# A change to a kernel

A Trainium2 kernel in raw Bass. Each change is traced through the code before it is run; then its result is given, and at the end why.

## The inputs

From the reference program:

~~~python
D_MODEL = 1024
BATCH = 1
SEQ = 512
DEPTH = 2
GRID_W = 64
CTX_LEN = 256
D_MIX = D_MODEL
D_RWKV = D_MIX // 4
RWKV_HEAD_DIM = 64
RWKV_HEADS = D_RWKV // RWKV_HEAD_DIM
DECAY_LORA = 64
ICL_LORA = 64
D_CONV = D_MIX // 4
CONV_WIDTH = 3
D_ATTN = D_MIX // 2
DIFF_HEAD_DIM = 64
DIFF_V_DIM = 2 * DIFF_HEAD_DIM
DIFF_HEADS = D_ATTN // DIFF_V_DIM
Q_BLOCK = 128
ROPE_THETA = 10000.0
ROPE_AXIS_DIM = DIFF_HEAD_DIM // 2
NORM_EPS = 1e-6
RWKV_GN_EPS = 64e-5
IN_SPLITS = (D_RWKV, D_RWKV, D_RWKV, DECAY_LORA, DECAY_LORA, ICL_LORA, ICL_LORA, D_RWKV,
             D_CONV, D_CONV, D_CONV, D_CONV,
             D_ATTN, D_ATTN, D_ATTN, D_ATTN)
D_IN = 4 * D_RWKV + 2 * DECAY_LORA + 2 * ICL_LORA + 4 * D_CONV + 4 * D_ATTN
CHUNK = 64
N_LEFT_CHUNKS = 8
BAND = (N_LEFT_CHUNKS + 1) * CHUNK
HEAD_DIM = 64
N_HEADS_A = 8
N_HEADS_B = 8
A_W = N_HEADS_A * HEAD_DIM
B_W = N_HEADS_B * HEAD_DIM
MIX_W = A_W + B_W
REL_CLIP = 256
LRU_WIDTH = D_MODEL
LRU_BLOCKS = 4
CONV_WIDTH_2 = 4
def setup_inputs(seed=0):
    out = dict(first_inputs(seed))
    for name, value in second_inputs(seed + 1).items():
        if name != "x":
            out[name + "_2"] = value
    return out
def setup_inputs(seed=0):
    import zlib
    import numpy as np
    out = dict(_drawn_inputs(seed))
    spreads = {}
    factors = {'rwkv_w_up': 5.761,
     'rwkv_ln_g': 3.906,
     'rwkv_ln_b': 30.235,
     'diff_subln_g': 2.734,
     'rg_b_a_2': 58.555,
     'rg_b_i_2': 27.394}
    for name, (base, spread) in spreads.items():
        noise = np.random.default_rng([zlib.crc32(name.encode()), seed]).standard_normal(out[name].shape)
        drawn = base * np.exp(spread * noise) if base else spread * noise
        out[name] = __import__('jax').numpy.asarray(drawn.astype(out[name].dtype))
    for name, factor in factors.items():
        out[name] = (out[name] * factor).astype(out[name].dtype)
    return out
~~~

## The kernel

This version passes the check below. Parts that the changes do not touch are left out, as marked.

~~~python
import itertools
import math
from contextlib import ExitStack
import numpy as np
import concourse.bass as bass
from concourse import mybir
ALU = mybir.AluOpType
ACT = mybir.ActivationFunctionType
AXX = mybir.AxisListType.X
F32 = mybir.dt.float32
F32R = mybir.dt.float32r
P = 128
D = 1024
NB = D // P
SEQ, CTX = 512, 256
TOK = SEQ + CTX
NT = TOK // P
DEPTH = 2
CH = 64
# ... lines 20 to 39 left out
def constant_columns():
    cols, parts = {}, []
    def put(name, a):
        cols[name] = (sum(p.shape[1] for p in parts), a.shape[1])
        parts.append(a.astype(np.float32))
# ... lines 45 to 52 left out
    for d in range(2):
        before = t[:, None] < s[None, :] if d == 0 else t[:, None] > s[None, :]
# ... lines 55 to 62 left out
    put("reset", np.tile(np.arange(TOK // CH * (CH + 1)) % (CH + 1) != 0, (P, 1)))
# ... lines 64 to 74 left out
def build_program(nc, t, out):
    with ExitStack() as ctx:
# ... lines 77 to 94 left out
        VC = place("VC", [P, 3, P])
# ... lines 96 to 100 left out
        mix = place("mix", [P, NB, TOK])
# ... lines 102 to 117 left out
        ident, headones, ones, ident2, pick = cc("ident"), cc("headones"), cc("ones"), cc("ident2"), cc("pick")
        PW = [ctx.enter_context(nc.psum_tensor(f"PW{i}", [P, 1024], F32)) for i in range(4)]
        def bank(i):
            return PW[i // 2][:, (i % 2) * 512:(i % 2) * 512 + 512]
# ... lines 122 to 127 left out
        class Signal:
            def __init__(self, name, total):
                self.sem, self.base = S(name), totals.get(name, 0)
                totals[name] = self.base + total
# ... lines 132 to 135 left out
        def add_stage(name, body, iters, ntok, rhs, outs):
            st = dict(name=name, body=body, iters=iters, ntok=ntok, rhs=rhs, outs=outs, U=len(body), no=len(outs))
# ... lines 138 to 151 left out
        def turns(st):
            n, lo = st["iters"], 1 if st["g0"] == 0 or "ready" in st or "ramp" in st or "first" in st else 0
# ... lines 154 to 168 left out
        def sp_stage(sp, st):
            def do(i, last):
                for u, (v, k0, kb, c0, cstep, o, first, fin) in enumerate(st["body"]):
                    g = i * st["U"] + (st["g0"] + u)
                    wait_pos(sp, S("w_split"), g - 1)
                    sp.dma_start(wraw[:, u % 2, 0:kb, :], v[:, k0:k0 + kb, bass.ds(i * cstep + c0, P)]) \
                        .then_inc(S(f"w_landed{u % 2}"), 16)
            run_turns(sp, st, do)
# ... lines 177 to 190 left out
        def split_and_evac(eng, which, part, st):
            def do(i, last):
                for u, desc in enumerate(st["body"]):
# ... lines 194 to 196 left out
                    if nxt is not None and not ("ramp" in st and isinstance(i, int) and i == 0 and u == 0):
                        part(eng, i, st, u + 1, nxt)
# ... lines 199 to 210 left out
        def pe_ramp(pe, st, ramp, accs, rhs, n):
            pe.wait_ge(S("w_split"), st["g0"] + 2)
            for k in range(8):
                if k == 7:
                    ramp.pe_sum(pe, 7)
                pe.wait_ge(*ramp.ready(k))
# ... lines 217 to 226 left out
        def pe_stage(pe, st):
            def do(i, last):
                if "ramp" in st and isinstance(i, int) and i == 0:
                    for _ in pe_ramp(pe, st, st["ramp"], [PW[o][:, 0:st["ntok"]] for o in range(2)], st["rhs"], st["ntok"]):
                        pass
                    return
                for u, (v, k0, kb, c0, cstep, o, first, fin) in enumerate(st["body"]):
# ... lines 234 to 241 left out
                    for s0, s1 in SEGS[st["ntok"]]:
                        acc = PW[o % 2][:, s0:s1]
                        for k in range(kb):
                            if "ready" in st and isinstance(i, int) and i == 0 and u == 0 and s0 == 0:
                                pe.wait_ge(*st["ready"](k))
# ... lines 247 to 252 left out
        class Dense:
            def __init__(self, name, units, rhs, ready=None):
                self.units, self.rhs, self.ready = units, rhs, ready
                self.ramp = sum(len(u["segs"]) for u in units[:2]) if ready else 0
# ... lines 257 to 282 left out
            def pe_ramp(self, e):
                rhi, rlo = self.rhs
                e.wait_ge(S("w_split"), self.st["g0"] + 2)
                for k in range(8):
                    e.wait_ge(*self.ready(k))
# ... lines 288 to 297 left out
                for _ in range(self.chunks(0) + self.chunks(1) - 8):
# ... lines 299 to 302 left out
            def sp(self, sp):
                sp_stage(sp, self.st)
            def pe(self, e):
                rhi, rlo = self.rhs
                g0 = self.st["g0"]
                if self.ready:
# ... lines 309 to 336 left out
            def act(self, a):
                for i, (u, j, s0, s1, last) in enumerate(self.segs):
                    for c in range(len(self.ks(i))):
                        if c == 0 and i:
                            self.evac(a, i - 1)
                        if c == 1 and j == 0 and not (self.ready and u == 0):
# ... lines 343 to 348 left out
            def dve(self, v):
                for i, (u, j, s0, s1, last) in enumerate(self.segs):
                    for c in range(len(self.ks(i))):
                        if c == 2 and j == 0 and not (self.ready and u == 0):
                            nxt = self.body[u + 1] if u + 1 < len(self.body) else self.st["next"]
# ... lines 354 to 359 stand in the diff
        def to(dest, func=ACT.Copy, ntok=None):
            def ev(eng, i, o, acc):
                n = acc.shape[1]
                d = dest[:, bass.ds(i * 2 + o, 1), 0:n].rearrange("p a n -> p (a n)")
# ... lines 364 to 383 left out
        assert all(CONST_AT[n_][0] < NEARLY for n_ in ("ident", "ones", "pick"))
# ... lines 385 to 396 left out
        def sp_rows(sp):
            def rows(i, at, ap, n):
                sp.dma_start(VR[at:at + n, i, :], ap).then_inc(S("vec_rows"), 16)
# ... lines 400 to 421 left out
            for n, key in (("mix_pre", "norm_mix_pre_2"), ("mix_post", "norm_mix_post_2"),
                           ("ffn_pre", "norm_ffn_pre_2"), ("ffn_post", "norm_ffn_post_2")):
                rows(2, b[n], t[key].rearrange("l (k p) -> (l k) p", p=P), 16)
            for l in range(DEPTH):
                sp.dma_start(lamb[:, l, :], t["diff_lambda"][l].rearrange("a b -> (a b)").unsqueeze(0)
                              .to_broadcast([P, 256])).then_inc(S("lam_rows"), 16)
        N_ROWS = 16 * (12 * DEPTH + 9)
        def sp_inputs(sp):
            for dst, src in ((const[:, 0:NEARLY], t["const"][:, 0:NEARLY]),
                             (crow[0:8, :], t["c"][0].rearrange("(k p) -> k p", p=P)),
                             (crow[8:16, :], t["c_ctx"].rearrange("(k p) -> k p", p=P))):
                sp.dma_start(dst, src).then_inc(S("first_inputs"), 16)
            for T in range(NT):
                src = t["x"][0, T * P:(T + 1) * P, :] if T < 4 else t["ctx"][0, (T - 4) * P:(T - 3) * P, :]
                sp.dma_start(xtok[:, T, :], src).then_inc(S(f"x_landed{T}"), 16)
            sp_rows(sp)
# ... lines 438 to 463 left out
        def pe_inputs(pe):
            pe.wait_ge(S("first_inputs"), 48)
            pe.transpose(bank(6)[:, 496:512], crow[0:16, :], ident[0:16, 0:16]).then_inc(S("c_cols"), 1)
            for r in range(2 * NT):
# ... lines 468 to 475 left out
                if r == 2 * NT - 3:
                    pe.wait_ge(S("vec_rows"), N_ROWS)
                    for i, n in ((0, LROWS), (1, LROWS), (2, B2ROWS)):
                        ins = pe.transpose(bank(6)[:, i * P:i * P + n], VR[0:n, i, :], ident[0:n, 0:n])
# ... lines 480 to 518 left out
        def dve_inputs(dve):
# ... lines 520 to 532 left out
            for T in range(NT):
# ... lines 534 to 536 left out
                if T < 2:
                    dve.tensor_copy(diag[:, T, 0, :], ident)
                dve.tensor_scalar(diag[:, T % 2, 1, :], ident, xroot[:, T:T + 1], None, ALU.mult) \
# ... lines 540 to 571 left out
        def dve_lambdas(dve):
# ... lines 573 to 582 left out
            E, A, Q, R, Z = (ltmp[:, i, :] for i in range(5))
# ... lines 584 to 654 left out
        def stream_phase(*sts, before=(), pe=None, dve=None, act=None):
            for what in ("ready", "first"):
                if before and what in before[-1]:
                    sts[0][what] = before[-1][what]
            def engine(which, stage, after):
                def run(e):
                    for part in before:
                        if which in part:
                            part[which](e)
                    for st in sts:
                        stage(e, st)
# ... lines 666 to 672 stand in the diff
            a.activation(work, sums, ACT.Ln, scale=1.0 / count, bias=eps)
            a.drain()
            return a.activation(dst, work, ACT.Exp, scale=-0.5)
        def squares_beside(name, m, place_at, make_stage):
            ring = place_at(f"msq_{name}", [P, 2, TOK], 0)
            total = place_at(f"msum_{name}", [P, TOK], 6 * K1)
# ... lines 679 to 687 left out
            def add(eng, i, o):
                w = st["ntok"]
                eng.wait_ge(S(f"evac_done{o % 2}"), i + (st["o0"] // 2 + 1))
                eng.tensor_tensor(total[:, 0:w], total[:, 0:w], ring[:, o, 0:w], ALU.add)
                eng.drain().then_inc(added.sem, 1)
            st["after"] = add
            def zero(v):
                v.memset(total[:], 0.0)
# ... lines 696 to 698 left out
            return st, total, dict(dve=zero, act=table)
# ... lines 700 to 703 left out
        def post_norm(name, m, total, ntok, gcol):
            segs = SEGS[ntok]
            _, root, rstd, tmp = norm_buffers("post" + name)
            summed, rooted, xnew = (Signal(f"post_{n_}", c) for n_, c in (("summed", 1), ("rooted", 1), ("x", NB)))
            def act(a):
                a.wait_ge(summed.sem, summed.at(1))
                inverse_root(a, rstd[:, 0:ntok], root[:, 0:ntok], PW[2][:, 0:ntok], D, epsc[:, 0:1]) \
                    .then_inc(rooted.sem, 1)
            def pe(e):
# ... lines 713 to 718 stand in the diff
                    for s, (s0, s1) in enumerate(segs):
                        v.scalar_tensor_tensor(out=tmp[:, b % 2, s0:s1], in0=m[:, b, s0:s1], scalar=gcol(b, s),
                                               in1=rstd[:, s0:s1], op0=ALU.mult, op1=ALU.mult)
                    if b:
# ... lines 723 to 728 left out
            return dict(pe=pe, act=act, dve=dve, xnew=xnew)
        def pre_norm(name, ntok, gcol, shift, xnew=None, into=None):
# ... lines 731 to 752 left out
                    ins.then_inc(rounded.sem, 1)
            def pe(e):
                for b in range(NB):
                    e.wait_ge(made.sem, made.at(b + 1))
# ... lines 757 to 762 stand in the diff
                    for s, (s0, s1) in enumerate(segs):
                        ins = v.scalar_tensor_tensor(out=to_lo[:, b, s0:s1], in0=tmp[:, b % 2, s0:s1], scalar=shift(b, s),
                                                     in1=to_hi[:, b, s0:s1].bitcast(F32), op0=ALU.add, op1=ALU.subtract)
# ... lines 766 to 777 left out
            return dict(pe=pe, act=act, dve=dve, ready=lambda k: (low_done.sem, low_done.at(k + 1)))
        class Ramp:
            def __init__(self, name, m, total, gpost, gpre, into):
                self.m, self.total, self.gpost, self.gpre, self.into = m, total, gpost, gpre, into
# ... lines 782 to 788 left out
                     ("pre_summed", NB), ("pre_rounded", NB), ("pre_low", NB), ("pre_rooted", 1)))
            def ready(self, k):
                return self.low.sem, self.low.at(k + 1)
            def halves(self, ap):
# ... lines 793 to 798 stand in the diff
                 .then_inc(self.summed.sem, 1)
            def act(self, a, st):
                a.wait_ge(self.summed1.sem, self.summed1.at(1))
                inverse_root(a, self.root1, self.work, self.halves(PW[2][:, 0:SEQ]), D, epsc[:, 0:1]).then_inc(self.rooted1.sem, 1)
# ... lines 803 to 833 left out
        def split_mix(ntok):
            hr, low_done = Signal("mix_rounded", NB), Signal("mix_low", NB)
            def act(a):
                for b in range(NB):
                    a.activation(hhi[:, b, 0:ntok], mix[:, b, 0:ntok], ACT.Copy).then_inc(hr.sem, 1)
            def dve(v):
                for b in range(NB):
                    v.wait_ge(hr.sem, hr.at(b + 1))
                    v.tensor_tensor(hlo[:, b, 0:ntok], mix[:, b, 0:ntok], hhi[:, b, 0:ntok].bitcast(F32),
                                    ALU.subtract).then_inc(low_done.sem, 1)
            return dict(act=act, dve=dve, ready=lambda k: (low_done.sem, low_done.at(k + 1)))
        def conv_mixer(l, full, before, late=None):
# ... lines 846 to 850 left out
            def put(j, func):
                return lambda a, s0, s1, acc: a.activation(cb[:, j, s0:s1], acc, func)
            units = [dict(w=kview(t["w_in"][l]), k0=0, kb=8, col=C_CONV + P * j, segs=SEGS[n],
                          evac=put(j, ACT.Silu if j >= 6 else ACT.Copy)) for hp in range(2) for j in (2 + hp, 4 + hp, hp, 6 + hp)]
            dense = Dense(f"conv{l}", units, (hhi, hlo), ready=before[-1]["ready"])
# ... lines 856 to 873 left out
            def dve_gated(v, hp):
                evacuated(v, 4 * hp + 2)
                v.tensor_tensor(y[:, 0:n], y[:, 0:n], cb[:, hp, 0:n], ALU.mult)
                v.drain()
                evacuated(v, 4 * hp + 3)
                v.tensor_tensor(mix[:, 2 + hp, 0:n], y[:, 0:n], cb[:, 6 + hp, 0:n], ALU.mult)
                v.drain()
            order = []
            for i in range(8):
                for c in range(dense.chunks(i)):
                    order.append(("unit", i))
                    if i in (2, 6) and c == 3:
                        order.append(("conv", i // 4))
                    if i == 4 and c == 3:
                        order.append(("gated", 0))
# ... lines 889 to 894 left out
            order.append(("unit", 8))
            if late:
                order.append(("turned", MFIRST + 7))
            order.append(("gated", 1))
            def pe_program(e):
                for part in before:
                    part["pe"](e)
                units_ = dense.pe(e)
                for name, i in order:
                    if name == "unit":
# ... lines 905 to 909 left out
            def act_program(a):
                for part in before:
                    part["act"](a)
                    if part is before[0] and not late:
                        hi_part(a, 0, dense.st, 1, dense.body[1])
                units_ = dense.act(a)
                for name, i in order:
                    if name == "unit":
# ... lines 918 to 920 left out
            def dve_program(v):
                if not late:
                    lo_part(v, 0, dense.st, 1, dense.body[1])
                for part in before:
                    part["dve"](v)
                units_ = dense.dve(v)
                for name, i in order:
                    if name == "unit":
# ... lines 929 to 931 left out
                    elif name == "gated":
                        dve_gated(v, i)
# ... lines 934 to 938 left out
            def sp_program(sp):
                for part in before:
                    if "sp" in part:
                        part["sp"](sp)
                dense.sp(sp)
            phase(f"conv{l}", sp=sp_program, pe=pe_program, act=act_program, dve=dve_program,
                  **({"pool": pool_inputs} if late else {}))
        def attention(l, full):
# ... lines 947 to 963 left out
            def put(dest, h):
                return lambda a, s0, s1, acc: a.activation(dest[:, h, s0:s1], acc, ACT.Copy)
            def ringed(dest, h, sig, count):
                def ev(a, s0, s1, acc):
                    if h >= 2 and s0 == 0:
                        a.wait_ge(sig.sem, sig.at(count))
# ... lines 970 to 979 left out
            for h in range(4):
                for j, (dest, c0, m) in enumerate(((q, C_AQ, n), (k, C_AK, TOK), (vch, C_AV, TOK))):
                    ev = ringed(dest, h, *((sc_, 2 * HS * (h - 1)), (sc_, 2 * HS * (h - 1)), (vt, 2 * (h - 1)))[j])
                    units.append(dict(w=w, k0=0, kb=8, col=c0 + P * h, segs=SEGS[m], evac=ev))
            for h in range(4):
                units.append(dict(w=w, k0=0, kb=8, col=C_AZ + P * h, segs=SEGS[n], evac=put(z, h)))
# ... lines 986 to 1009 left out
            def part(i, half):
                nk = keys(i)[1]
                return (range(0, min(4, nk)), range(4, nk))[half]
            def pe_turn(e, i, half):
                kts = part(i, half)
# ... lines 1015 to 1047 left out
            def pe_sums(e, h, is_ctx):
# ... lines 1049 to 1051 left out
                e.matmul(bank(7)[:, 0:w], ones, osb[:, 1, 0:w], start=True, stop=True).then_inc(osum.sem, 1)
# ... lines 1053 to 1139 left out
            for h in range(4):
                nxt = range(3 * (h + 1), 3 * (h + 2)) if h < 3 else range(12, 16)
                total = sum(dense.chunks(u) for u in nxt)
# ... lines 1143 to 1170 left out
            def pe_program(e):
# ... lines 1172 to 1186 left out
            def act_program(a):
# ... lines 1188 to 1206 left out
            def dve_program(v):
# ... lines 1208 to 1222 left out
            silu, gated = Signal("attn_silu", 4), Signal("attn_gated", 1)
# ... lines 1224 to 1227 left out
            def dve_gate(v):
# ... lines 1229 to 1231 left out
                v.drain().then_inc(gated.sem, 1)
            return dict(act=act_gate, dve=dve_gate, done=(gated.sem, gated.at(1)))
        def rwkv(l, full, gates):
# ... lines 1235 to 1273 left out
            def put(dest, o, func=ACT.Copy):
                def ev(a, s0, s1, acc):
                    if dest is lora and o == 0 and s0 == 0:
                        a.wait_ge(*gates["done"])
                    return a.activation(dest[:, o, s0:s1], acc, func)
                return ev
# ... lines 1280 to 1403 left out
            def engine(e, units_, jobs, first=None):
                if first:
                    first(e)
                for u in range(len(stream_units)):
                    for c in range(dense.chunks(u)):
                        next(units_, None)
                        for what, *args in jobs.get((u, c), ()):
                            what(e, *args)
                next(units_, None)
# ... lines 1413 to 1430 left out
            def count(name, n):
                return Signal(f"rw_{name}", n * NBATCH)
            decays, r_decays, ends, AR_made, BK_made = (count(n_, 2) for n_ in ("decays", "r_decays", "ends", "AR", "BK"))
            Lb, Lk, turned_ab, turned_kw = (count(n_, 1) for n_ in ("Lb", "Lk", "turned_ab", "turned_kw"))
            mb, mk, unit, xt, ab_out, kw_out = (count(n_, m_) for n_, m_ in (
# ... lines 1436 to 1469 left out
            def pe_p1(e, j, lv, d):
                if lv == 0:
                    wait(e, unit, 1, j, 1)
# ... lines 1473 to 1504 left out
            def pe_scores(e, j, i):
# ... lines 1506 to 1516 left out
                ins.then_inc((Lb, Lk)[i].sem, 1)
            def pe_turned(e, j, i):
# ... lines 1519 to 1531 left out
                for d in range(2):
                    for hp in range(2):
                        ins = e.transpose(bank(d)[:, 256 + hp * P:256 + (hp + 1) * P], BK[:, d, hp, 2 + i, :], ident)
# ... lines 1535 to 1559 left out
            def pe_own(e, j, step):
# ... lines 1561 to 1566 left out
                for hp, what, four in steps_of(step):
                    if what and not has_y(j):
                        continue
                    for part in range(2):
                        for d, pi, e_ in four:
                            re, rp, dh = half(e_), half(pi), 4 * d + 2 * hp + e_
                            vv = vtok[rp, T[d], (2 * hp + e_) * CH:(2 * hp + e_ + 1) * CH]
                            if what == 0:
                                l_, r_ = ((MBj[rp, dh, 2, :], AWj[rp, dh, 0, :]), (MKj[rp, dh, 0, :], vv))[part]
                            else:
                                l_, r_ = ((AWj[rp, dh, 0, :], MBj[rp, dh, 1, :]), (vv, MKj[rp, dh, 1, :]))[part]
                            ins = e.matmul(own_at(d, hp, pi, re, what), l_, r_, start=step + hp + what + part == 0,
                                           stop=step + hp + part == 3 and what == int(has_y(j)))
# ... lines 1580 to 1646 left out
            def keys_and_queries(g, j, d):
                s = tiles(j)[d]
                A, R = AR[:, d, :, 0, :], AR[:, d, :, R_of(j), :]
# ... lines 1650 to 1671 left out
            def dve_mask(v, j, i, e_):
                M = (MB, MK)[i][j % 2]
                wait(v, (Lb, Lk)[i], 1, j, 1)
# ... lines 1675 to 1677 left out
            def dve_unit(v, j):
                v.drain()
                L = MB[j % 2][:, :, 0, :]
                v.tensor_tensor(L, L, ident2.unsqueeze(1).to_broadcast([P, 8, CH]), ALU.add).then_inc(unit.sem, 1)
# ... lines 1682 to 1726 left out
            def dve_y(v, j, added):
                if added is y_own:
                    wait(v, own_out, 1, j, 1)
                if has_y(j):
                    for d in range(2):
                        s = tiles(j)[d]
                        y = mix[:, 0:2, s].rearrange("p h (i b) -> p h i b", i=2)
# ... lines 1734 to 1736 left out
            def slot(s):
                b, a = s - 1, s + 1
                for name, j, lv, d in (
# ... lines 1740 to 1742 left out
                        ("p23", s, 2, 0), ("y_own", b, 0, 0), ("ends", a, 0, 0), ("p23", s, 2, 1), ("p1", s, 3, 0), ("Lb", a, 0, 0),
                        ("mask_b", a, 0, 0), ("p1", s, 3, 1), ("mask_b", a, 1, 0), ("decayed", b, 0, 0), ("p23", s, 3, 0),
                        ("p23", s, 3, 1), ("p1", s, 4, 0), ("Lk", a, 0, 0), ("mask_k", a, 0, 0), ("p1", s, 4, 1),
                        ("chain", b, 0, 0), ("mask_k", a, 1, 0), ("state", b, 0, 0), ("p23", s, 4, 0), ("p23", s, 4, 1),
                        ("decayed", b, 1, 0), ("ab", a, 0, 0), ("p1", s, 5, 0), ("p1", s, 5, 1), ("unit", a, 0, 0),
                        ("ab_out", a, 0, 0), ("chain", b, 1, 0), ("state", b, 1, 0), ("y", b, 0, 0), ("p23", s, 5, 0),
                        ("p23", s, 5, 1), ("decays", a + 1, 0, 0), ("kw", a, 0, 0), ("r_decays", a + 1, 0, 0), ("kw_out", a, 0, 0)):
                    if 0 <= j < NBATCH:
# ... lines 1751 to 1756 stand in the diff
                    elif name == "p23":
                        pe_p23(e, j, lv, d)
                    elif name == "xa":
                        pe_xa(e, j)
# ... lines 1761 to 1763 left out
                        pe_own(e, j, lv)
                    elif name == "chain":
                        pe_chain(e, j, lv)
                    elif name in ("Lb", "Lk"):
# ... lines 1768 to 1773 stand in the diff
                for name, j, lv, d in program:
                    if name == "p23":
                        act_X(a, j, lv, d)
                    elif name == "xa_out":
# ... lines 1778 to 1791 left out
            def dve_scan(v):
# ... lines 1793 to 1795 left out
                for name, j, lv, d in program:
# ... lines 1797 to 1804 left out
                    elif name == "unit":
# ... lines 1806 to 1823 left out
            phase("rwkv chunks", pe=pe_scan, act=act_scan, dve=dve_scan, pool=pool_scan)
            y = mix[:, 0:2, :]
# ... lines 1826 to 1854 left out
            def act_high(a, b):
                if b < 2:
                    a.wait_ge(y_done.sem, y_done.at(b + 1))
                a.activation(hhi[:, b, 0:n], mix[:, b, 0:n], ACT.Copy).then_inc(rounded.sem, 1)
            def dve_low(v, b):
                v.wait_ge(rounded.sem, rounded.at(at_[b]))
                v.tensor_tensor(hlo[:, b, 0:n], mix[:, b, 0:n], hhi[:, b, 0:n].bitcast(F32), ALU.subtract).then_inc(low_done.sem, 1)
# ... lines 1862 to 1897 left out
            return dict(pe=pe_read, act=act_read, dve=dve_read, first=pe_first_unit)
        phase_of = {}
        before = []
        in_arena = lambda name, shape, off: arena(name, shape, off=48 * K1 + off)
        for l in range(DEPTH):
# ... lines 1903 to 1905 left out
            if l == 0:
                conv_mixer(l, full, [dict(sp=sp_inputs, pe=pe_inputs, act=act_inputs, dve=dve_inputs, ready=first_ready)],
                           late=True)
            else:
                conv_mixer(l, full, before + [pre_norm(f"{l}", TOK, v(0), v(1), before[0]["xnew"])])
# ... lines 1911 to 1913 left out
            st, total, zero = squares_beside(f"{l}", m, in_arena,
                                             lambda ev: plain(f"wout{l}", t["w_out"][l], 0, 8, n, (hhi, hlo), ev))
            stream_phase(st, before=[zero, read_out])
            if full:
                before = [post_norm(f"{l}", m, total, n, v(2))]
        b2 = lambda name, base=0: (lambda b: VC[:, 2, B2ROW[name] + base + b:B2ROW[name] + base + b + 1])
        def attn2(m, total, gpost):
# ... lines 1921 to 1924 left out
            mhi = place("mix2hi", [P, NB, SEQ], F32R, at=at_mix)
            mlo = place("mix2lo", [P, NB, SEQ], F32R, at=at_mix + 16 * K1)
# ... lines 1927 to 1953 left out
            g0, o0, nu = st["g0"], st["o0"], st["U"]
            ramp = Ramp("mix0", m, total, gpost, b2("mix_pre"), h2)
            def evacuated(o):
                return S(f"evac_done{o % 2}"), o0 // 2 + o // 2 + 1
            def pe_units(e):
                for half, _ in enumerate(pe_ramp(e, st, ramp, (bank(0), bank(1)), h2, SEQ)):
# ... lines 1960 to 1975 left out
            def act_units(a):
                for u in range(nu):
                    for kk in range(8):
                        if kk == 1 and u:
                            hi_part(a, 0, st, u + 1, body[u + 1] if u + 1 < nu else st["next"])
                        yield
            def dve_units(v):
# ... lines 1983 to 1985 left out
                for u in range(nu):
                    for kk in range(8):
                        if kk == 0 and u:
                            evac(u - 1)
                        if kk == 2 and u:
                            lo_part(v, 0, st, u + 1, body[u + 1] if u + 1 < nu else st["next"])
                        yield
                evac(nu - 1)
# ... lines 1994 to 2082 left out
            def act_out(a, tr):
                a.wait_ge(sg["pv"], tr + 1)
                a.activation(mhi[:, block_of(tr), :], bank(7), ACT.Copy).then_inc(sg["mixhi"], 1)
# ... lines 2086 to 2154 left out
            def dve_out(v, tr):
                v.wait_ge(sg["mixhi"], tr + 1)
                b = block_of(tr)
                v.tensor_tensor(mlo[:, b, :], bank(7), mhi[:, b, :].bitcast(F32), ALU.subtract).then_inc(sg["out"], 1)
# ... lines 2159 to 2169 left out
            order = [("unit", 0)] * (24 - HALF) + [("slot", -1, 1)] + [("unit", 0)] * HALF
            for s in range(STEPS + 3):
                for half in range(2):
                    order.append(("slot", s, half))
                    if s < STEPS - 4:
                        order += [("unit", 0)] * HALF
                    elif s == STEPS - 4 and half == 0:
                        order.append(("unit", 0))
            def merged(units, slot):
                def run(e):
                    todo = units(e)
                    for item in order:
                        if item[0] == "unit":
# ... lines 2183 to 2186 left out
            def pe_program(e):
                ramp.pe(e)
                merged(pe_units, pe_slot)(e)
            def act_program(a):
                ramp.act(a, st)
                merged(act_units, act_slot)(a)
            def dve_program(v):
                ramp.dve(v, st)
                merged(dve_units, dve_slot)(v)
            def sp_units(sp):
                for u, (v, k0, kb, c0, cstep, o, first, fin) in enumerate(body):
                    if u == 2:
                        sp.wait_ge(S("phase_end"), 3 * phase_of["attn2"])
                        sp.wait_ge(S("bias_stored"), 16)
                        src = bass.AP(fwdd.tensor, fwdd.offset, [[1, P], [LR, 8], [1, SEQ]])
                        sp.dma_start(bias[:, :, :], src).then_inc(S("bias_tile"), 16)
                    sp.wait_ge(S("w_split"), g0 + u - 1)
                    sp.dma_start(wraw[:, u % 2, 0:kb, :], v[:, k0:k0 + kb, c0:c0 + P]).then_inc(S(f"w_landed{u % 2}"), 16)
            def pool_program(pool):
# ... lines 2206 to 2208 left out
            phase("attention 2", sp=sp_units, pool=pool_program, pe=pe_program, act=act_program, dve=dve_program)
            return mhi, mlo
        def ffn(l, m, total, gpost):
# ... lines 2212 to 2216 left out
            ramp = Ramp(f"ffn{l}", m, total, gpost, b2("ffn_pre", 8 * l), (hhi, hlo))
# ... lines 2218 to 2226 left out
            def dve_gated(eng, i, o):
                if o == 0:
                    return
                eng.drain()
                eng.wait_ge(silu.sem, i + silu.at(1))
                eng.tensor_tensor(gb[:, 1, :], gb[:, 0, :], gb[:, 1, :], ALU.mult)
                eng.drain()
                hi = fhi[:, bass.ds(i, 1), :].rearrange("p a n -> p (a n)")
                eng.tensor_copy(hi, gb[:, 1, :])
                eng.drain()
                lo = flo[:, bass.ds(i, 1), :].rearrange("p a n -> p (a n)")
                eng.tensor_tensor(lo, gb[:, 1, :], hi.bitcast(F32), ALU.subtract)
                eng.drain()
            body = [(wg, 0, 8, 0, P, 0, True, True), (wu, 0, 8, 0, P, 1, True, True)]
            st_gu = add_stage(f"gateup{l}", body, FB, SEQ, (hhi, hlo), [("dve", ev_gate), ("dve", ev_up)])
            st_gu["ramp"], st_gu["after"], st_gu["after_act"] = ramp, dve_gated, act_silu
            def pe_program(e):
                ramp.pe(e)
                pe_stage(e, st_gu)
            def act_program(a):
                ramp.act(a, st_gu)
                split_and_evac(a, "act", hi_part, st_gu)
            def dve_program(v):
                ramp.dve(v, st_gu)
                split_and_evac(v, "dve", lo_part, st_gu)
            phase(f"gateup{l}", sp=lambda sp: sp_stage(sp, st_gu), pe=pe_program, act=act_program,
                  dve=dve_program)
# ... lines 2254 to 2259 left out
            st, total, zero = squares_beside(f"f{l}", m, in_arena2, lambda ev: add_stage(
                f"down{l}", body, NB // 2, SEQ, (fhi, flo), [("act", ev)] * 2))
            stream_phase(st, before=[zero])
            return m, total
        def recurrent(m, total, gpost):
# ... lines 2265 to 2269 left out
            xr, A, U, xc, gate, TH = (here_at(n_, j) for j, n_ in enumerate(("rgx", "rgA", "rgU", "rgxc", "rggate", "rgTH")))
            mlo, mhi = here_at("mix3lo", 0, F32R), here_at("mix3hi", 1, F32R)
            xcr, gm, p1, lns, lnd, mul, hs, gel, gp, mh, ml = (S(f"rg_{n_}") for n_ in (
                "xc", "mm", "gates", "logs", "logdiff", "mult", "hs", "gelu", "gated", "mixhi", "mixlo"))
            col = lambda name, i: VC[:, 2, B2ROW[name] + i:B2ROW[name] + i + 1]
            body, outs = [], []
            for u in range(16):
                body.append((w, 0, 8, 1024 + P * u if u < 8 else P * (u - 8), 0, u, True, True))
                def ev(eng, i, o, acc, u=u):
                    return ramp.scale(eng, xr[:, u, :] if u < 8 else gate[:, u - 8, :], acc)
                outs.append(("dve", ev))
            st = add_stage("rgxg", body, 1, SEQ, h2, outs)
            g0, o0, nu = st["g0"], st["o0"], st["U"]
            ramp = Ramp("mix1", m, total, gpost, b2("mix_pre", 8), h2)
            def evacuated(o):
                return S(f"evac_done{o % 2}"), o0 // 2 + o // 2 + 1
            def pe_units(e):
                for half, _ in enumerate(pe_ramp(e, st, ramp, (bank(0), bank(1)), h2, SEQ)):
# ... lines 2288 to 2303 left out
            def act_units(a):
                for u in range(nu):
                    for kk in range(8):
                        if kk == 1 and u:
                            hi_part(a, 0, st, u + 1, body[u + 1] if u + 1 < nu else st["next"])
                        yield
            def dve_units(v):
# ... lines 2311 to 2313 left out
                for u in range(nu):
                    for kk in range(8):
                        if kk == 0 and u:
                            evac(u - 1)
                        if kk == 2 and u:
                            lo_part(v, 0, st, u + 1, body[u + 1] if u + 1 < nu else st["next"])
                        yield
                evac(nu - 1)
# ... lines 2322 to 2346 left out
            def act_gates(a, b):
# ... lines 2348 to 2351 left out
                a.activation(TH[:, b, :], A[:, b, :], ACT.Tanh, scale=scl[:, 6, b:b + 1]).then_inc(p1, 1)
# ... lines 2353 to 2355 left out
            def act_logs(a, b):
# ... lines 2357 to 2359 left out
                a.activation(xr[:, b, :], TH[:, b, :], ACT.Ln, scale=2.0, bias=epsc[:, 3:4])
                a.activation(A[:, b, :], A[:, b, :], ACT.Exp, scale=scl[:, 6, 8 + b:9 + b])
                a.drain()
                a.activation(TH[:, b, :], TH[:, b, :], ACT.Ln, bias=1.0).then_inc(lns, 1)
            def dve_logs(v, b):
                v.wait_ge(lns, b + 1)
                v.tensor_tensor(TH[:, b, :], xr[:, b, :], TH[:, b, :], ALU.subtract).then_inc(lnd, 1)
            def act_mult(a, b):
                a.wait_ge(lnd, b + 1)
                a.activation(TH[:, b, :], TH[:, b, :], ACT.Exp, scale=0.5).then_inc(mul, 1)
            def dve_scan(v, b):
                v.wait_ge(mul, b + 1)
                v.tensor_tensor(U[:, b, :], U[:, b, :], TH[:, b, :], ALU.mult)
                v.drain()
                v.tensor_tensor_scan(TH[:, b, :], A[:, b, :], U[:, b, :], 0.0, ALU.mult, ALU.add).then_inc(hs, 1)
# ... lines 2375 to 2384 stand in the diff
            def dve_mixlo(v, b):
                v.wait_ge(mh, b + 1)
                v.tensor_tensor(mlo[:, b, :], TH[:, b, :], mhi[:, b, :].bitcast(F32), ALU.subtract).then_inc(ml, 1)
            beside = {}
            def put(at, *names):
                beside.setdefault(at, []).extend(names)
            for pair in range(4):
                put(16 * pair + 19, ("conv", pair))
            for b, at in enumerate((29, 33, 45, 49, 76, 81, 86, 91)):
                put(at, ("gates", b))
                put(at + 2, ("input", b))
            for first, at in ((0, 53), (4, 94)):
                for j in range(4):
                    put(at + 4 * j, ("logs", first + j))
# ... lines 2399 to 2413 stand in the diff
                for name, b in order:
                    if name == "unit":
                        next(dense, None)
                    elif name == "gates":
                        pe_gates(e, b)
            def act_program(a):
                ramp.act(a, st)
                dense = act_units(a)
                for name, b in order:
                    if name == "unit":
# ... lines 2424 to 2430 left out
                    elif name == "gelu":
                        act_gelu(a, b)
                    elif name == "mix":
                        act_mixhi(a, b)
            def dve_program(v):
                ramp.dve(v, st)
                dense = dve_units(v)
                for name, b in order:
                    if name == "unit":
# ... lines 2440 to 2442 left out
                    elif name == "input":
                        dve_input(v, b)
                    elif name == "logs":
                        dve_logs(v, b)
# ... lines 2447 to 2473 stand in the diff
        phase("last norm", **{e: last[e] for e in ("pe", "act", "dve")})
        otok = arena("otok", [P, 4, D])
        def pe_out(e):
            for T in range(4):
                if T >= 2:
                    e.wait_ge(S("out_rows"), T - 1)
                for b in range(NB):
                    ins = e.transpose(PW[T % 2][:, b * P:(b + 1) * P], xT[:, b, T * P:(T + 1) * P], ident)
# ... lines 2482 to 2486 left out
        def sp_out(sp):
            for T in range(4):
                sp.wait_ge(S("out_rows"), T + 1)
                sp.dma_start(out[0, T * P:(T + 1) * P, :], otok[:, T, :]).then_inc(S("out_stored"), 16)
            sp.wait_ge(S("out_stored"), 64)
        phase("output", sp=sp_out, pe=pe_out, dve=dve_out)
# ... lines 2493 to 2500 left out
        def _(sp):
            for ph in phases:
                if "sp" in ph:
                    ph["sp"](sp)
        @block.gpsimd
        def _(pool):
# ... lines 2507 to 2510 left out
        def _(pe):
            run(pe, "pe")
        @block.scalar
        def _(act):
            run(act, "act")
        @block.vector
        def _(dve):
# ... lines 2518 to 2523 left out
def kernel(**inputs):
# ... lines 2525 to 2532 left out
    _, table = constant_columns()
# ... lines 2534 to 2539 left out
~~~

## The check

Each version is built for the chip and then run in the instruction-level simulator with its race detector on. The run must end, and the outputs must be finite and agree with the reference within bounds. A version can fail by a data race, a semaphore race, a deadlock, NaN or inf, wrong values, a read of memory that it has not written, or a refusal by the build. The simulator fills memory that was never written with NaN and refuses most reads of bytes that still belong to an earlier tile.

## Change 1, to the kernel above

~~~diff
--- before.py
+++ after.py
@@ -354,6 +354,9 @@
                             if nxt is not None:
                                 lo_part(v, 0, self.st, u + 1, nxt)
                         yield
+        def spin(e, i, count):
+            for _ in range(count):
+                e.matmul(bank(i)[:, 0:P], ones, ident, start=True, stop=True)
         phases = []
         def phase(name, **engines):
             phases.append(engines)
@@ -666,7 +669,9 @@
                     if after:
                         after(e)
                 return run
-            phase(sts[0]["name"], sp=lambda sp: [sp_stage(sp, st) for st in sts], pe=engine("pe", pe_stage, pe),
+            more = {"pool": lambda pool: [part["pool"](pool) for part in before if "pool" in part]} \
+                if any("pool" in part for part in before) else {}
+            phase(sts[0]["name"], sp=engine("sp", sp_stage, None), **more, pe=engine("pe", pe_stage, pe),
                   act=engine("act", lambda e, st: split_and_evac(e, "act", hi_part, st), act),
                   dve=engine("dve", lambda e, st: split_and_evac(e, "dve", lo_part, st), dve))
         def inverse_root(a, dst, work, sums, count, eps):
@@ -713,6 +718,7 @@
                 for s0, s1 in segs:
                     ins = e.matmul(PW[2][:, s0:s1], ones, total[:, s0:s1], start=True, stop=True)
                 ins.then_inc(summed.sem, 1)
+                spin(e, 7, 24)
             def dve(v):
                 v.wait_ge(rooted.sem, rooted.at(1))
                 for b in range(NB):
@@ -757,6 +763,7 @@
                     for s0, s1 in segs:
                         ins = e.matmul(PW[3][:, s0:s1], ones, sq[:, b % 2, s0:s1], start=b == 0, stop=b == NB - 1)
                     ins.then_inc(summed.sem, 1)
+                spin(e, 5, 20)
             def dve(v):
                 def low(b):
                     v.wait_ge(rounded.sem, rounded.at(b + 1))
@@ -793,6 +800,7 @@
                 return ap.rearrange("p (a b) -> p a b", a=2)
             def pe(self, e):
                 e.matmul(PW[2][:, 0:SEQ], ones, self.total[:, 0:SEQ], start=True, stop=True).then_inc(self.summed1.sem, 1)
+                spin(e, 7, 24)
             def pe_sum(self, e, b):
                 e.wait_ge(self.squared.sem, self.squared.at(b + 1))
                 e.matmul(PW[3][:, 0:SEQ], ones, self.sq[:, b % 4, :], start=b == 0, stop=b == NB - 1) \
@@ -1751,6 +1759,7 @@
                         yield name, j, lv, d
             program = [item for s in range(-1, NBATCH + 1) for item in slot(s)]
             def pe_scan(e):
+                spin(e, 7, 20)
                 for name, j, lv, d in program:
                     if name == "p1":
                         pe_p1(e, j, lv, d)
@@ -1768,6 +1777,8 @@
                         pe_scores(e, j, name == "Lk")
                     elif name in ("ab", "kw"):
                         pe_turned(e, j, name == "kw")
+                    if j == 0 and name in ("Lb", "Lk", "ab"):
+                        spin(e, 7, 5)
             def act_scan(a):
                 act_decays(a, 0)
                 act_r_decays(a, 0)
@@ -2375,10 +2386,10 @@
             def act_gelu(a, b):
                 a.wait_ge(*evacuated(8 + b))
                 a.activation(gate[:, b, :], gate[:, b, :], ACT.Gelu_apprx_tanh).then_inc(gel, 1)
-            def dve_gated(v, b):
-                v.wait_ge(gel, b + 1)
-                v.drain()
-                v.tensor_tensor(TH[:, b, :], TH[:, b, :], gate[:, b, :], ALU.mult).then_inc(gp, 1)
+            def gated(e, b):
+                e.wait_ge(gel, b + 1)
+                e.wait_ge(hs, b + 1)
+                e.tensor_tensor(TH[:, b, :], TH[:, b, :], gate[:, b, :], ALU.mult).then_inc(gp, 1)
             def act_mixhi(a, b):
                 a.wait_ge(gp, b + 1)
                 a.activation(mhi[:, b, :], TH[:, b, :], ACT.Copy).then_inc(mh, 1)
@@ -2399,15 +2410,14 @@
                     put(at + 4 * j + 2, ("mult", first + j))
             put(119, *[("gelu", b) for b in range(6)])
             put(122, ("gelu", 6))
-            for b in range(6):
-                put(121 + b, ("gated", b))
+            for b in range(3):
                 put(122 + b, ("mix", b))
             order = []
             for u in range(nu):
                 for c in range(8):
                     order.append(("unit", u))
                     order += beside.get(8 * u + c, [])
-            order += [("unit", nu), ("gelu", 7), ("gated", 6), ("mix", 6), ("gated", 7), ("mix", 7)]
+            order += [("unit", nu), ("gelu", 7), ("mix", 3), ("gated", 6), ("mix", 4), ("gated", 7), ("mix", 5), ("mix", 6), ("mix", 7)]
             def pe_program(e):
                 ramp.pe(e)
                 dense = pe_units(e)
@@ -2447,27 +2457,29 @@
                     elif name == "mult":
                         dve_scan(v, b)
                     elif name == "gated":
-                        dve_gated(v, b)
+                        gated(v, b)
                     elif name == "mix":
                         dve_mixlo(v, b)
             def pool_program(pool):
                 pool.wait_ge(S("phase_end"), 3 * phase_of["rg"])
                 pool.dma_start(wa[:], t["rg_w_a_2"][0].rearrange("n (k p) j -> p (n k) j", p=P)).then_inc(S("rg_w"), 16)
                 pool.dma_start(wi[:], t["rg_w_i_2"][0].rearrange("n (k p) j -> p (n k) j", p=P)).then_inc(S("rg_w"), 16)
+                for b in range(6):
+                    gated(pool, b)
             phase_of["rg"] = len(phases)
-            phase("rg", pool=pool_program, sp=lambda sp: sp_stage(sp, st), pe=pe_program, act=act_program, dve=dve_program)
-            return mhi, mlo
+            return mhi, mlo, dict(pool=pool_program, sp=lambda sp: sp_stage(sp, st), pe=pe_program, act=act_program,
+                                  dve=dve_program), lambda k: (ml, k + 1)
         mixed = attn2(m, total, lambda b: v(2)(b, 0))
         m0 = arena("mo0", [P, NB, SEQ], off=8 * K1)
         st, total, zero = squares_beside("b20", m0, in_arena, lambda ev: plain("wout2", t["attn_w_out_2"][0], 0, 8, SEQ,
                                                                                mixed, ev))
         stream_phase(st, before=[zero])
         m, total = ffn(0, m0, total, b2("mix_post"))
-        mixed = recurrent(m, total, b2("ffn_post"))
+        *mixed, rg_part, rg_ready = recurrent(m, total, b2("ffn_post"))
         m1 = arena("mo1", [P, NB, SEQ], off=24 * K1)
         st, total, zero = squares_beside("b21", m1, in_arena, lambda ev: plain("wout3", t["rg_w_out_2"][0], 0, 8, SEQ,
                                                                                mixed, ev))
-        stream_phase(st, before=[zero])
+        stream_phase(st, before=[rg_part, dict(zero, ready=rg_ready)])
         m, total = ffn(1, m1, total, b2("mix_post", 8))
         ffn_gain = b2("ffn_post", 8)
         last = post_norm("ffn1", m, total, SEQ, lambda b, s: ffn_gain(b))
~~~

### Trace

**Step 1. Hunks in order.**
- `spin(e, i, count)`: new helper. It issues `count` matmuls of `ones` and `ident` into columns 0:128 of bank i, `start=True, stop=True`, with no increment.
- `stream_phase`: SP now goes through `engine("sp", sp_stage, None)`, and a `pool` entry is added when a part has one.
- `post_norm.pe`: `spin(e, 7, 24)`. `pre_norm.pe`: `spin(e, 5, 20)`. `Ramp.pe`: `spin(e, 7, 24)`.
- `pe_scan`: `spin(e, 7, 20)` at the start, and five more after `Lb`, `Lk`, `ab` of j == 0.
- rg: `dve_gated` becomes `gated(e, b)`. The drain is replaced by a wait on `hs`. It touches `TH`, `gate`, `gel`, `hs`, `gp`.
- rg order: gated 0..5 leave the list, mix 0..2 stay at 122..124, and the tail is rewritten.
- `pool_program`: runs gated 0..5. `recurrent` returns a part and a `ready`, and the rg phase is merged into wout3.

**Step 2. Spin operands.** Do `ones` and `ident` exist, in SBUF, before the first spin? `ident` already feeds `pe.transpose` and `ones` already feeds `e.matmul(PW[2][:, s0:s1], ones, ...)`. Both come from `const`, loaded in the first phase. The output is 128 fp32 columns, within one bank. Legal.

**Step 3. Spin in `post_norm` and `pre_norm`.** `bank(i)` is `PW[i // 2]`, half `i % 2`. Bank 7 is therefore the upper half of `PW[3]`, and bank 5 the upper half of `PW[2]`.
- `post_norm`: ACT reads `PW[2][:, 0:ntok]`, banks 4 and 5, while PE spins in bank 7. Disjoint.
- `pre_norm`: the sums go to `PW[3]`, banks 6 and 7, with `start=b == 0`. This follows the bank 7 spin on PE, whose matmuls stay in program order, and `start` clears the bits again.
- The bank 5 spin: could ACT still be reading bank 5 for `post_norm`? PE has waited on `made.at(NB)`. `made` comes from the new x, which comes after `rooted`, the increment on the last activation of `inverse_root`. That chain orders the read before the spin, so far as the printed lines show it.

**Step 4. Spin in `Ramp` and `pe_scan`.**
- `Ramp.pe` writes bank 4 and `pe_sum` later bank 6 (`PW[3][:, 0:SEQ]`); bank 7 is neither.
- In `pe_scan`, j == 0 with `Lb`, `Lk`, `ab` occurs only at s = -1, since these names carry `a = s + 1`. At s = -1, `b = -2` is filtered out, so no `own` or `chain` of an earlier batch is in flight. `pe_turned` uses `bank(d)`, banks 0 and 1. The bank of `pe_scores` is left out, so a clash with bank 7 there cannot be decided from the printed lines.

**Step 5. `stream_phase` and the merge.** Does SP still run every stage? `engine` loops over `before`, calls `part["sp"]`, then calls `sp_stage(e, st)` for each st. The other callers pass `zero` (`dve`, `act`) and `read_out` (`pe`, `act`, `dve`, `first`), neither with `sp` or `pool`. `phase_of["rg"] = len(phases)` is set just before the merged phase is appended by `stream_phase`, so the index is right.

Does wout3 read `mhi`/`mlo` too early without the barrier? `before[-1]` carries `ready=rg_ready`, so `pe_stage` waits `ml >= k+1` for k = 0..7 at i == 0, u == 0. `turns` peels the first turn when "ready" is in st. `ml` is raised only by DVE's `dve_mixlo`, in the order 0..7, so each count names one block. `mh` precedes it, hence `mhi` is covered.

Do writes of `m1`, the ring or `total` hit live rg buffers? The first evacuation follows all eight `ml` waits, so ACT's reads of `TH` and both engines' reads of `gate` are over. `zero` follows `dve_mixlo(7)` on DVE itself. The offsets of `here_at` are left out.

**Step 6. `gated` on Pool: operands.** `TH` and `gate` are SBUF, fp32, and no PSUM operand is involved, so GpSimd may run it. Inputs: `wait_ge(gel, b + 1)` covers ACT's gelu, and `wait_ge(hs, b + 1)` covers the DVE scan of TH. Each is raised by one engine in block order: gelu 0..5 at 119, 6 at 122, 7 in the tail; scans 0..7. The removed `drain` is replaced by the `hs` wait, also for DVE's own 6 and 7.

**Step 7. `gp`, counted by block.** Writers: Pool raises it for b = 0..5 and DVE for b = 6, 7, both through `.then_inc(gp, 1)`. The reader is ACT: `a.wait_ge(gp, b + 1)`, then it reads `TH[:, b, :]`.

Can a DVE increment stand in for a Pool one? The tail is gelu 7, mix 3, gated 6, mix 4, gated 7, mix 5, mix 6, mix 7.
- First trip: mix 0 waits gp >= 1. DVE issues `gated(v, 6)` only after `dve_mixlo(3)`, which waits `mh >= 4`, and that follows `act_mixhi(3)`. So only Pool can have raised gp to 1, 2, 3 and 4. Blocks 0..3 are sound.
- Middle: after `mh >= 4`, DVE knows Pool's blocks 0..3 are done. `gated(v, 6)` waits `gel >= 7` and `hs >= 7`, neither of which comes from Pool. It raises gp by 1. If Pool is still on block 4, gp goes 4 to 5 by DVE.
- ACT's `act_mixhi(4)` waits gp >= 5. That count is met by {Pool 0..4} or by {Pool 0..3, DVE 6}. In the second case ACT copies `TH[:, 4, :]` while Pool is multiplying it in place.
- Next: `dve_mixlo(4)` waits `mh >= 5`, then DVE runs gated 7. `act_mixhi(5)` waits gp >= 6, met by Pool 0..5, or by Pool 0..4 with DVE 6, and so on.
- Last: mix 7 waits 8, which needs all eight. Sound.

Does any other line order DVE's gated 6 after Pool's gated 5? Pool's only increments in this part are on `rg_w` (16 each, from its DMAs) and `gp`. DVE never waits on `gp` in the printed lines; it reaches Pool only through `mh`, which at that point is 4. Nothing orders Pool's fifth and sixth increments against DVE's first. Pool and DVE are separate instruction streams that synchronise only through semaphores, as the Trainium skill's big-picture page says. The suspicion stands.

**Step 8. Does it also deadlock?** Pool's gated b needs gelu b and scan b, and neither waits on Pool beyond the early weight loads. ACT's gelu 6 at 122 stands before mix 0 in that slot or later and does not depend on `gp`. No cycle shows.

**Step 9. Weighing.** The certain structural fault is on `gp`: two unordered engines raise one counter, and the waits for 5 and 6 can be met by either. The racing read of `TH[:, 4, :]` or `TH[:, 5, :]` depends on Pool lagging behind; with Pool ahead, the values come out right. The ambiguity of the wait is present on every schedule, so a semaphore race is the first failure expected, with a data race on `TH` as the second reading. The unseen banks of `pe_scores` rank below both.

Verdict before the run: it fails with a semaphore race (chance of passing: 12 in 100).

### Result

The version failed with a semaphore race.

~~~text
SemaphoreRace: DVE (I-21553) increments semaphore 200:rg_gated from 6 to 7 and is not ordered after Activation (I-17680)'s wait for it >= 5, which can be met by Pool (I-1218) (incremented it to 5) and also by this update: on hardware the wait may pass after either.
~~~

## Trying a fix

Step 7 found this: DVE's 6 to 7 is `gated(v, 6)`, unordered with Activation's wait >= 5 in `act_mixhi(4)`, which Pool's block 4 met. The repair must order DVE's increments after Pool's six; a wait on `gp` supplies that without another semaphore, also for `act_mixhi(5)`.

~~~diff
--- before.py
+++ after.py
@@ -2458,4 +2458,5 @@
                         dve_scan(v, b)
                     elif name == "gated":
+                        v.wait_ge(gp, b)
                         gated(v, b)
                     elif name == "mix":
~~~

DVE now raises `gp` for block 6 only after Pool's six increments, and for block 7 only after its own seventh, so each count names one block. Pool's blocks need only `gel` and `hs` up to 6, all raised before DVE's new wait, so no cycle arises. The count of semaphores stays as it was. The risk left is a hidden second fault from the removed phase boundary before `wout3`, whose buffer offsets are not printed. Chance of passing: 80 in 100.

The patched version passed the check.

The pass confirms that the wait on `gp` closes the reported race and adds no deadlock in the simulator; the patched version was not run on a chip. It cures the fault. The word "must" in the try is too strict: ordering DVE's increments after Pool's six is one repair, and a counter of DVE's own, which Activation waits on for blocks 6 and 7, is another. The patch gives up the overlap of DVE's blocks 6 and 7 with Pool's last blocks, which the separate counter would keep. The spins and the merged phase were not tested alone, so neither is proven singly.

## Why change 1 failed

The rule is the message's own: a wait must not be satisfiable by different unordered increments. An increment that the wait did not count is safe when it is ordered after the wait, or after the increments that the wait counted.

In the passing kernel `dve_gated` was the only incrementer of `gp`, in block order.

A run on a chip could give wrong values (not tried): the skill's overview page says engines are ordered only through semaphores.

The trace in hindsight. Step 7 decided it and holds: `mh >= 4` covers Pool's blocks 0..3 only. Step 9 lists the waits for 5 and 6; the wait for 7 is ambiguous too, since Pool 0..4 with DVE 6 and 7 also make 7. The result settles which class of failure comes first; the data race on `TH` stays unshown. The bank of `pe_scores` in step 4 and the offsets in step 5 rested on left-out lines; the patched version passed the check with both unchanged.

To carry over. When part of a loop that increments one counting semaphore moves to another engine, check for each wait that every increment it does not count is ordered after the wait or after the increments that it counts. Ordering the second engine's first increment after the first engine's last is one way to get this; a counter for each engine is another.
